# A change to a kernel

A Trainium2 kernel in raw Bass. Each change is traced through the code before it is run; then its result is given, and at the end why.

## The inputs

From the reference program:

~~~python
D_MODEL = 1024
BATCH = 1
SEQ = 2048
DEPTH = 2
DEC_BATCH = 8
DEC_SEQ = 1
PAST_LEN = 4096
PAGE_SIZE = 128
HEAD_DIM = 64
GROUP_W = D_MODEL // 4
CONV_W = GROUP_W
CONV_K = 3
RWKV_W = GROUP_W
RWKV_HEADS = RWKV_W // HEAD_DIM
LORA_W = 64
LORA_A = 64
RWKV_SHIFT_W = 3 * RWKV_W + LORA_W + LORA_A
MLA_HEADS = GROUP_W // HEAD_DIM
Q_RANK = 256
KV_RANK = 128
NOPE_DIM = 64
ROPE_DIM = 32
V_DIM = HEAD_DIM
MLA_W = MLA_HEADS * V_DIM
N_MEM = 256
MEM_HEADS = 4
MEM_W = MEM_HEADS * HEAD_DIM
D_MIX = CONV_W + RWKV_W + MLA_W + MEM_W
IN_SPLITS = (CONV_W, CONV_W, CONV_W, CONV_W, RWKV_SHIFT_W, RWKV_W, Q_RANK, KV_RANK, ROPE_DIM, MLA_W, MEM_W, MEM_W)
D_IN = 4 * CONV_W + RWKV_SHIFT_W + RWKV_W + Q_RANK + KV_RANK + ROPE_DIM + MLA_W + 2 * MEM_W
RWKV_SPLITS = (RWKV_W, RWKV_W, RWKV_W, LORA_W, LORA_A)
Q_BLOCK = 128
RMS_EPS = 1e-6
LNX_EPS = 64e-5
ROPE_BASE = 10000.0
DECAY_SCALE = 0.6065306597
MLA_SCALE = (NOPE_DIM + ROPE_DIM) ** -0.5
NEG_INF = -1e30
~~~

The reference program's inputs, by name, type and shape:

~~~text
x_prompt: float32 [1, 2048, 1024]
x_sample: float32 [8, 1, 1024]
cache_ckv: float32 [2, 320, 128, 128]
cache_krope: float32 [2, 320, 128, 32]
cache_mem_k: float32 [2, 8, 256, 4, 64]
cache_mem_v: float32 [2, 8, 256, 4, 64]
state_conv: float32 [2, 8, 2, 256]
state_rwkv_shift: float32 [2, 8, 896]
state_rwkv: float32 [2, 8, 4, 64, 64]
page_table: int32 [8, 32]
mem_prompt: float32 [1, 256, 1024]
pre_norm_g: float32 [2, 1024]
post_norm_g: float32 [2, 1024]
w_in: float32 [2, 1024, 3360]
w_out: float32 [2, 1024, 1024]
conv_w: float32 [2, 3, 256]
rwkv_mu: float32 [2, 896]
rwkv_w0: float32 [2, 256]
rwkv_w2: float32 [2, 64, 256]
rwkv_a0: float32 [2, 256]
rwkv_a2: float32 [2, 64, 256]
rwkv_k_k: float32 [2, 256]
rwkv_k_a: float32 [2, 256]
rwkv_r_k: float32 [2, 4, 64]
rwkv_lnx_g: float32 [2, 256]
rwkv_lnx_b: float32 [2, 256]
mla_q_norm_g: float32 [2, 256]
mla_w_uq: float32 [2, 256, 384]
mla_kv_norm_g: float32 [2, 128]
mla_w_uk: float32 [2, 128, 4, 64]
mla_w_uv: float32 [2, 128, 4, 64]
mem_norm_g: float32 [2, 1024]
w_mem_k: float32 [2, 1024, 256]
w_mem_v: float32 [2, 1024, 256]
~~~

## The kernel

This version passes the check below. Parts that the changes do not touch are left out, as marked.

~~~python
from contextlib import ExitStack
import concourse.bass as bass
import numpy as np
from concourse import mybir
F32 = mybir.dt.float32
BF16 = mybir.dt.bfloat16
I32 = mybir.dt.int32
ALU = mybir.AluOpType
ACT = mybir.ActivationFunctionType
AX = mybir.AxisListType.X
MULT, ADD, SUB, POW, MAX, MIN = ALU.mult, ALU.add, ALU.subtract, ALU.pow, ALU.max, ALU.min
P = 128
D = 1024
KD = D // P
L = 2
S = 2048
NS = 8
T = 256
NB = S // T
IT = NB + 1
C = 64
HD = 64
NH = 4
PAST, PAGE, NPHYS = 4096, 128, 320
NPG = PAST // PAGE
R, RD, NOPE = 128, 32, 64
NM = 256
KC = 512
DECAY = 0.6065306597
EPS, LN_EPS = 1e-6, 64e-5
MLA_SCALE = (NOPE + RD) ** -0.5
MEM_SCALE = HD ** -0.5
NEG = -1e30
STEPS = sum((b // 2 + 1) * 8 for b in range(NB))
GROUPS = [("wlal", 1792, 128), ("k", 1280, 256), ("r", 1024, 256), ("v", 1536, 256), ("ckv", 2432, 192),
# ... lines 36 to 91 left out
    def __init__(self, l, block, m=None, e=None):
        self.m, self.e = m, e
        self.l, self.block, self.prompt = l, block, block is not None
        self.px = l * IT + block + 1 if self.prompt else l * IT
        self.ot = l * IT + (block if self.prompt else NB)
# ... lines 97 to 102 left out
        self.steps = 0
        self.turns = self.prompt and block + 1 < NB
class Sig:
    def __init__(self, ctx, nc, name, n, base=0):
        self.h, self.n, self.base = ctx.enter_context(nc.semaphore(name)), n, base
    def at(self, it, k):
        return it * self.n + (k + self.base)
def build_program(nc, a):
    ctx = ExitStack()
    with ctx:
        def sb(name, shape, dt=F32):
            return ctx.enter_context(nc.sbuf_tensor(name, shape, dt))
        begun = []
        def sig(name, n, base=0):
            s = Sig(ctx, nc, name, n, base)
            if base:
                begun.append(s)
            return s
# ... lines 121 to 126 left out
        mix = sb("mix", [P, 8, T])
        pr = sb("pr", [P, 7, T + 1])
        halo = sb("halo", [P, 7])
        qd = sb("qd", [P, 2, T])
        ckr = sb("ckr", [P, T])
        krr = sb("krr", [RD, T])
# ... lines 133 to 139 stand in the diff
        wukn = sb("wukn", [P, 256])
        wukT = sb("wukT", [64, NH, R])
        wuv = sb("wuv", [P, 256])
        w2a2 = sb("w2a2", [P, 256])
        vecrow = sb("vecrow", [NVEC, P])
        vec = sb("vec", [P, NVEC])
# ... lines 146 to 155 stand in the diff
        KR = sb("KR", [P, 2, 2, 2, P])
# ... lines 157 to 159 left out
        X0 = sb("X0", [P, 2, P]); SA = sb("SA", [P, 2, P]); BD = sb("BD", [P, 2, HD]); Sd = sb("Sd", [P, 2, HD])
        qr = sb("qr", [NOPE + RD, NH, T])
# ... lines 162 to 181 stand in the diff
        An = [flat3(OO)[:, i * 256:(i + 1) * 256].rearrange("p (h t) -> p h t", h=NH) for i in (0, 1)]
        Om = [flat3(OO)[:, i * 256:(i + 1) * 256].rearrange("p (h t) -> p h t", h=NH) for i in (2, 3)]
        ge = OO[:, 4, 0:64].rearrange("p (i t) -> p i t", i=8)
        sqn = mix[:, 5:8, :]
# ... lines 186 to 198 stand in the diff
        shn = Q96f[0:NS, 0:896]
        cvn = qr[0:2 * NS, 0, :]
        memx = hT[:, :, :].rearrange("p k t -> p (k t)")[:, 0:2 * D].rearrange("p (j d) -> p j d", j=2)
# ... lines 202 to 226 left out
        def mx(B):
            return mix if B.prompt else smix
        ident, bones, ones = K("ident"), K("bones"), K("ones")
# ... lines 230 to 276 left out
        s_ql = sig("latent_queries_done", 1)
# ... lines 278 to 291 stand in the diff
        s_ntr = sig("rwkv_natural_ready", 4)
# ... lines 293 to 306 left out
        s_sur = sig("state_updated", 4)
        s_y = sig("rwkv_out_done", 4)
        s_yr = sig("rwkv_out_read", 4)
# ... lines 310 to 312 left out
        s_lvr = sig("rwkv_group_done", 1)
# ... lines 314 to 325 stand in the diff
        s_mx = sig("mem_max_ready", 2)
# ... lines 327 to 373 left out
        def prompt_loop(eng, body, l):
# ... lines 375 to 390 stand in the diff
                sp.sem_inc(s.h, 1)
# ... lines 392 to 394 left out
            for l in range(L):
                sl = bass.ds(l, 1)
                count = [0]
                def put(dst, src):
                    sp.dma_start(dst, src).then_inc(s_lw.h, 16)
# ... lines 400 to 402 left out
                def rows(name, src):
                    n = dict(VECS)[name]
                    sp.dma_start(vecrow[VOFF[name]:VOFF[name] + n, :], src.rearrange("a (n p) -> (a n) p", p=P)).then_inc(s_lvl.h, 16)
# ... lines 406 to 424 left out
                def load_x(px, tok):
                    sp.wait_ge(s_xn.h, s_xn.at(px, 0))
                    src = xres[sl, bass.ds(tok, T), :].rearrange("a (t p) d -> p (a t) d", p=P)
# ... lines 428 to 485 left out
                def prompt_block(B, m, e):
# ... lines 487 to 498 left out
                    src = xres[sl, bass.ds(B.tok, T), :].rearrange("a (t p) d -> p (a t) d", p=P)
# ... lines 500 to 531 left out
        def _(pe):
            def mm(out, lhsT, rhs, start=True, stop=True):
                return pe.matmul(out, lhsT, rhs, start=start, stop=stop, skip_group_check=True)
            def tr(out, in_, w):
                return pe.transpose(out, in_, ident[0:w, 0:w])
# ... lines 537 to 543 left out
            def turn_x(px, j, k=1, bank=6):
                if j and bank == 6:
                    pe.wait_ge(s_hT.h, s_hT.at(px, j))
                pe.wait_ge(s_xn.h, s_xn.at(px, j + k))
# ... lines 548 to 550 left out
            def halves(bank, n, parts=P):
                return PP[bank][0:parts, :].rearrange("p (a t) -> p a t", a=2)[:, :, 0:n]
            def tile(B, t, k0=0, k1=KD):
                g, i, c, f = TILES[t]
                bank = tile_bank(t)
                if k0 == 0:
# ... lines 557 to 561 left out
                        pe.wait_ge(s_pa.h, s_pa.at(B.ip, t - 3))
# ... lines 563 to 573 stand in the diff
                        pe.wait_ge(s_pa.h, s_pa.at(B.ip, t - 1))
# ... lines 575 to 589 left out
            def rest(B, n):
                for s in range(B.steps, B.steps + n):
# ... lines 592 to 608 left out
                    elif s < 32:
# ... lines 610 to 613 left out
                        if s % 2 == 0:
                            tr(PP[7][:, j * P:(j + 1) * P], ckr[:, j * P:(j + 1) * P], P)
                        else:
# ... lines 617 to 624 stand in the diff
                key_norms(B)
# ... lines 626 to 630 left out
            def lora(B):
                pe.wait_ge(s_of.h, s_of.at(B.ot if B.prompt else B.l * IT + 1, 0))
# ... lines 633 to 638 left out
            def key_norms(B):
                pe.wait_ge(s_sq.h, s_sq.at(B.it, 1))
                mm(halves(6, B.n), bones, T2[:, :, 0:B.n]).then_inc(s_sqd.h, 1)
# ... lines 642 to 666 left out
            def latents(B):
                w = min(B.n, P)
                pe.wait_ge(s_qla.h, s_qla.at(B.it, 1))
                pe.wait_ge(s_krr.h, s_krr.at(B.it, 1))
# ... lines 671 to 677 stand in the diff
                bonus(B)
# ... lines 679 to 755 left out
                for j in range(2):
                    for c in range(2):
# ... lines 758 to 789 left out
                        for p in range(2):
                            for h in range(2):
                                o = PP[4 + c][half(h), p * 64:(p + 1) * 64]
                                mm(o, nats[j][half(c), p, 0, half(h)], gram[j][half(c), 2 * p + h, 2, :], False, False)
# ... lines 794 to 858 stand in the diff
                    q = slice(64 * h, 64 * h + 64)
# ... lines 860 to 862 left out
            def memory(B):
                def turn(j):
                    pe.wait_ge(s_mn.h, s_mn.at(B.ip, j + 1))
                    b0 = 6 * j
                    for q in range(4):
                        for t in range(2):
                            last = tr(PP[b0 + q // 2][:, (q % 2) * T + t * P:(q % 2) * T + (t + 1) * P],
                                      Pm[j][:, q, t * P:(t + 1) * P], P)
                    last.then_inc(s_mt.h, 1)
                def values(j):
                    if j == 0:
                        pe.wait_ge(s_rw.h, s_rw.at(B.it, 2))
                    pe.wait_ge(s_mtr.h, s_mtr.at(B.ip, j + 1))
                    for h in range(2):
                        for p in range(2):
                            for t in range(2):
                                last = mm(PP[2][64 * h:64 * h + 64, p * T + j * P:p * T + (j + 1) * P],
                                          memV[:, t, (2 * p + h) * 64:(2 * p + h) * 64 + 64],
                                          PTm[j][:, h, 2 * p + t, :], t == 0, t == 1)
                    return last
# ... lines 883 to 885 left out
                values(1).then_inc(s_mo.h, 1)
            def group_norm(B, part):
                if part == 0:
                    if B.prompt:
                        pe.wait_ge(s_yr.h, s_yr.at(B.ip, 4))
# ... lines 891 to 897 stand in the diff
                    mm(halves(2, B.n), bones, T2[:, :, 0:B.n]).then_inc(s_lv.h, 1)
            def project_out(B):
# ... lines 900 to 902 left out
                pe.wait_ge(s_mix.h, s_mix.at(B.ot, 1))
                if B.prompt:
                    pe.wait_ge(s_uvr.h, s_uvr.at(B.ip, 1))
# ... lines 906 to 966 left out
                def scores(half):
                    pe.wait_ge(s_dtr.h, s_dtr.at(n, 10 if half else 5))
                    out = [PP[7][32 * j:32 * j + 32, half * P:(half + 1) * P] for j in range(4)]
                    for c in range(4):
                        for j in range(4):
                            mm(out[j], QLz[:, 32 * c:32 * c + 32], kTs[j][:, c * P:(c + 1) * P], c == 0, False)
                    for j in range(4):
                        last = mm(out[j], QRz[:, b, :], krT[half][:, j * P:(j + 1) * P], False, True)
                    last.then_inc(s_ds.h, 1)
                def values():
                    pe.wait_ge(s_dxe.h, s_dxe.at(n, 1))
                    pe.wait_ge(s_dml.h, s_dml.at(n, 32))
                    mm(PP[7][:, 384:396], ones, sd[:, 52:64])
                    for p in range(2):
                        for t in range(2):
                            mm(PP[7][:, 400 + 2 * p:402 + 2 * p], dmv[:, t, p * P:(p + 1) * P], sd[:, 56 + 4 * t + 2 * p:58 + 4 * t + 2 * p],
                               t == 0, t == 1)
                    for c in range(32):
                        j = c % 4
                        last = mm(PP[7][32 * j:32 * j + NH, 256:384], Pb[:, 4 * c:4 * c + 4], pieces[c // 8][:, (c % 8) * P:(c % 8 + 1) * P],
                                  c < 4, c >= 28)
                    last.then_inc(s_dv.h, 1)
# ... lines 989 to 1080 left out
        def _(v):
            def drain():
                v.drain()
            def scalars(ap, n):
                return ap.unsqueeze(2).broadcast_to([ap.shape[0], ap.shape[1], n])
# ... lines 1086 to 1096 left out
            def halves(bank, n, parts=P):
                return PP[bank][0:parts, :].rearrange("p (a t) -> p a t", a=2)[:, :, 0:n]
# ... lines 1099 to 1285 left out
            def rwkv_chunks(B):
# ... lines 1287 to 1328 left out
                for j in range(2):
                    for c in range(2):
# ... lines 1331 to 1349 left out
                        last.then_inc(s_sur.h, 1)
                        drain()
            def centre(B):
                n = B.n
                y = yy[:, :, 0:n]
# ... lines 1355 to 1360 stand in the diff
                v.wait_ge(s_lv.h, s_lv.at(B.it, 1))
                v.tensor_scalar(T1[:, :, 0:n], halves(2, n), 1.0 / HD, LN_EPS, MULT, ADD).then_inc(s_rw.h, 1)
            def rwkv_finish(B):
# ... lines 1364 to 1372 left out
                drain()
# ... lines 1374 to 1434 stand in the diff
                for h in range(2):
                    v.tensor_reduce(top[:, 2 * h:2 * h + 2], halves(6 * j + h, T), AX, MAX)
                drain()
                v.tensor_scalar(neg, top, -MEM_SCALE, None, MULT).then_inc(s_mx.h, 1)
            def memory_norm(B, j):
                _, _, total, inv = mst[j]
# ... lines 1441 to 1444 left out
            def memory_out(B):
                v.wait_ge(s_mo.h, s_mo.at(B.ip, 1))
                v.scalar_tensor_tensor(mix[:, 6:8, :], mix[:, 6:8, :], 0.5, halves(2, T), MULT, MULT).then_inc(s_mix.h, 1)
# ... lines 1448 to 1517 left out
            def sample_queries(l):
# ... lines 1519 to 1525 left out
                src = PP[4][:, 0:32].rearrange("p (h b) -> p b h", h=NH)
# ... lines 1527 to 1575 left out
            def sample_memory(l):
                v.reciprocal(msum[:, :, :, :].rearrange("p b a h -> p (b a h)"), msum[:, :, :, :].rearrange("p b a h -> p (b a h)"))
                drain()
                for h in range(2):
# ... lines 1580 to 1583 left out
                    mm_ = smix[H, 6:8, 0:NS].rearrange("p a b -> p b a")
                    last = v.scalar_tensor_tensor(mm_, mm_, 0.5, t4, MULT, MULT)
# ... lines 1586 to 1592 stand in the diff
            v.memset(QLz[:, :], 0.0)
# ... lines 1594 to 1596 left out
            for l in range(L):
# ... lines 1598 to 1605 left out
                v.wait_ge(s_mem["kv"].h, s_mem["kv"].at(l, 2))
# ... lines 1607 to 1632 left out
                    drain()
# ... lines 1634 to 1640 stand in the diff
                    centre(B)
# ... lines 1642 to 1683 left out
        def _(act):
# ... lines 1685 to 1691 left out
            for l in range(L):
                sl, sn = bass.ds(l, 1), bass.ds(l + 1, 1)
                def squares(sums, it, tiles, w, k):
                    for j in range(tiles):
                        act.activation(junk[0:w, j * D:(j + 1) * D], memx[0:w, j, :], ACT.Square, accum_out=st[0:w, j:j + 1]).then_inc(sums.h, k)
                act.wait_ge(s_mtl.h, s_mtl.at(l, 16))
                squares(s_mem["ss"], l, 2, P, 1)
                def memory_out():
                    act.wait_ge(s_mem["kvr"].h, s_mem["kvr"].at(l, 1))
# ... lines 1701 to 1707 stand in the diff
                            act.drain()
                        act.activation(out[:, 0:D], xin[:, j, :], ACT.Square, accum_out=st[:, j:j + 1]).then_inc(s_ss.h, 2 // tiles)
                    act.drain()
                def normalise(px, j, k=1):
                    if j:
                        act.wait_ge(s_xt.h, s_xt.at(px, j))
                    act.wait_ge(s_xr.h, s_xr.at(px, j + k))
                    act.mul(xn[:, :], xin[:, j, :], st[:, 4 + j:5 + j]).then_inc(s_xn.h, k)
                def take_h(px, j, cols, k=1, bank=6):
                    act.wait_ge(s_xt.h, s_xt.at(px, j + k))
# ... lines 1718 to 1723 left out
                def take_tile(B, t, o):
                    f = TILES[t][3]
                    bank = tile_bank(t)
# ... lines 1727 to 1732 left out
                def begin(B):
# ... lines 1734 to 1736 left out
                    def take(name):
                        for t, (g, i, c, f) in enumerate(TILES):
                            if GROUPS[g][0] != name:
                                continue
                            if name == "ckv":
                                o = ckr[:, 0:n] if i == 0 else krr[:, 0:n]
                            elif name in ("wlal", "k", "r", "v"):
                                o = dst[name][:, i, 1:1 + n]
                            else:
                                o = dst[name][:, i, 0:n]
                            if B.prompt:
                                take_tile(B, t, o)
                                if B.block:
                                    decode(B.unit, t)
                            else:
                                if f == 64:
                                    act.activation(krp[:, 0:n], sproj[RD:2 * RD, t, :], ACT.Copy)
                                act.activation(o, sproj[0:o.shape[0], t, :], ACT.Copy).then_inc(s_pas.h, 1)
                    def halves(bank, m, parts=P):
                        return PP[bank][0:parts, :].rearrange("p (a t) -> p a t", a=2)[:, :, 0:m]
                    def tanh():
                        act.wait_ge(s_shift.h, s_shift.at(it, 1))
                        act.activation(pr[0:64, 6, 1:1 + n], pr[0:64, 6, 1:1 + n], ACT.Tanh).then_inc(s_th.h, 1)
# ... lines 1760 to 1769 left out
                    for p in range(2):
                        act.activation(sw[:, p, 0:n], halves(4, n)[:, p, :], ACT.Tanh, bias=nvec[:, p:p + 1], scale=0.5)
                        last = act.activation(aa[:, p, 0:n], halves(5, n)[:, p, :], ACT.Tanh, bias=nvec[:, 2 + p:3 + p], scale=0.5)
                    last.then_inc(s_lor.h, 1)
                    take("qd")
                    act.wait_ge(s_sg.h, s_sg.at(it, 1))
                    act.activation(eP[:, :, 0:n], Ls[:, :, 0:n], ACT.Exp, scale=-DECAY)
                    if B.prompt:
                        act.activation(eN[:, :, :], Ls[:, :, :], ACT.Exp, scale=DECAY)
# ... lines 1779 to 1805 left out
                def decode(n, t):
# ... lines 1807 to 1832 left out
                    elif t == 9:
# ... lines 1834 to 1836 left out
                        for h in range(NH):
                            act.activation(pb[:, :, :, h], sc[:, :, h:16:NH], ACT.Exp, bias=sd[:, 28 + h:29 + h], scale=MLA_SCALE,
                                           accum_out=sd[:, 52 + h:53 + h])
# ... lines 1840 to 1846 left out
                def finish(B):
                    it, w = B.ot, min(B.n, P)
                    act.wait_ge(s_wou.h, s_wou.at(it, KD))
                    for j in range(B.tiles):
                        for i in range(2):
                            last = act.activation(junk[0:w, (2 * j + i) * 512:(2 * j + i + 1) * 512], PP[4 + 2 * j + i][0:w, :], ACT.Square,
                                                  accum_out=st[0:w, 8 + 2 * j + i:9 + 2 * j + i])
# ... lines 1854 to 1860 left out
                def block(B, m, e):
# ... lines 1862 to 1882 left out
                    def rwkv_out(n):
                        act.wait_ge(s_y.h, s_y.at(ip, n + 1))
                        if n == 0:
                            act.wait_ge(s_cv.h, s_cv.at(ip, 1))
                        act.activation(yy[:, :, n * 64:(n + 1) * 64], PP[4 + n % 2][:, 0:P].rearrange("p (a t) -> p a t", a=2), ACT.Copy).then_inc(s_yr.h, 1)
                    def gate(x, g):
                        act.drain()
                        act.activation(g[:, :, :], x, ACT.Tanh, scale=0.5).then_inc(s_ge.h, 1)
# ... lines 1891 to 1901 left out
                    for h in range(2):
                        last = act.activation(keysT[0:NOPE, h:h + 3:2, bass.ds(B.tok, T)],
                                              PP[6][64 * h:64 * h + 64, :].rearrange("p (a t) -> p a t", a=2), ACT.Copy)
# ... lines 1905 to 1916 stand in the diff
                    take_tile(B, 20, aa[:, 1, :])
                    gate(aa[:, :, :], sw)
                    if B.turns:
                        sum_squares(B.px + 1)
# ... lines 1921 to 1961 stand in the diff
                            last = act.activation(Pm[j][:, q, :], PP[6 * j + q // 2][:, (q % 2) * T:(q % 2) * T + T], ACT.Exp,
                                                  bias=mst[j][1][:, q:q + 1], scale=MEM_SCALE, accum_out=mst[j][2][:, q:q + 1])
# ... lines 1964 to 1994 left out
                px = l * IT
# ... lines 1996 to 2020 left out
        def _(pool):
# ... lines 2022 to 2114 left out
~~~

## The check

Each version is built for the chip and then run in the instruction-level simulator with its race detector on. The run must end, and the outputs must be finite and agree with the reference within bounds. A version can fail by a data race, a semaphore race, a deadlock, NaN or inf, wrong values, a read of memory that it has not written, or a refusal by the build. The simulator fills memory that was never written with NaN and refuses most reads of bytes that still belong to an earlier tile.

## Change 1, to the kernel above

~~~diff
--- before.py
+++ after.py
@@ -133,7 +133,7 @@
         mq = sb("mq", [P, 2, T])
         cxs = sb("cxs", [P, 2, T])
         u = sb("u", [P, 2, T + 2])
-        kv = sb("kv", [P, 8192 + 2048])
+        kv = sb("kv", [P, 8192 + 4096])
         memKT = sb("memKT", [P, 2, NM])
         memV = sb("memV", [P, 2, 256])
         wuq = sb("wuq", [P, 2, NH, P])
@@ -146,10 +146,9 @@
         postg = sb("postg", [P, D])
         cs = sb("cs", [NOPE + RD, 2, T])
         xin = sb("xin", [P, 2, D])
-        xn = sb("xn", [P, D])
         st = sb("st", [P, 48])
         T12 = sb("T12", [P, 4, T]); T1, T2 = T12[:, 0:2, :], T12[:, 2:4, :]
-        sw = sb("sw", [P, 2, T]); aa = sb("aa", [P, 2, T])
+        swaa = sb("swaa", [P, 4, T]); sw, aa = swaa[:, 0:2, :], swaa[:, 2:4, :]
         Ls = sb("Ls", [P, 2, T]); eP = sb("eP", [P, 2, T]); Bp = sb("Bp", [P, 2, T]); Kt = sb("Kt", [P, 2, T])
         bon = sb("bon", [P, 2, T])
         T3 = sb("T3", [P, 2, T])
@@ -162,20 +161,21 @@
         Q96 = sb("Q96", [NOPE + RD, NH, T])
         ql = sb("ql", [P, NH, NS]); qr2 = sb("qr2", [RD, NH, NS])
         Sm = sb("Sm", [P, 2, KC]); PT = sb("PT", [P, 2, 4, P]); OO = sb("OO", [P, 8, P]);
-        ml = sb("ml", [P, 6, 8])
+        ml = sb("ml", [P, 96]); mm4 = sb("mm4", [P, 4, 4])
         shs = sb("shs", [P, 7, NS]); cvs = sb("cvs", [P, 2, NS, 2]); raw = sb("raw", [P, 7, NS])
         nvec = sb("nvec", [P, 4])
-        cko = sb("cko", [NS, P]); kro = sb("kro", [P, 2, RD])
+        kro = sb("kro", [P, 2, RD])
         sns = sb("sns", [P, NS, NH])
         smix = sb("smix", [P, 8, NS]); sck = sb("sck", [P, NS]); smq = sb("smq", [P, 2, NS])
         QRz = sb("QRz", [P, NS, 32]); QLz = sb("QLz", [P, 4 * 36]); dav4 = sb("dav4", [P, P])
         mval = sb("mval", [P, NS, 2, 2]); msum = sb("msum", [P, NS, 2, 2]); sOT = sb("sOT", [P, NH, NS])
         sd = sb("sd", [P, 72]); dmx = sb("dmx", [8, 16]); fin = sb("fin", [P, 48])
         pgi = sb("pgi", [P, NS], I32); pgf = sb("pgf", [P, NS]); idf = sb("idf", [P, 5, NS])
-        idc = sb("idc", [P, 5, NS], I32); zerof = sb("zerof", [P, 32]); mhalf = sb("mhalf", [P, 1])
+        idc = sb("idc", [P, 5, NS], I32); zerof = sb("zerof", [P, 1]); mhalf = sb("mhalf", [P, 1])
         PP = [ctx.enter_context(nc.psum_tensor(f"bank{i}", [P, 512], F32)) for i in range(8)]
         keysT = kv[0:NOPE + RD, 0:8192].rearrange("p (h s) -> p h s", h=NH)
-        ckvN = kv[:, 8192:10240].rearrange("p (t r) -> p t r", r=R)
+        vals = kv[:, 8192:12288].rearrange("p (t c) -> p t c", c=256)
+        xn = swaa[:, :, :].rearrange("p a t -> p (a t)")
         heads = lambda t: t[:, :, :].rearrange("p a t -> p (a t)").rearrange("p (h t) -> p h t", t=P)
         flat3 = lambda t: t[:, :, :].rearrange("p a t -> p (a t)")
         flat4 = lambda t: t[:, :, :, :].rearrange("p a b t -> p (a b t)")
@@ -186,13 +186,21 @@
         yy = cxs
         Pm = [Sm[:, :, :].rearrange("p a (b t) -> p (a b) t", b=2), OO[:, :, :].rearrange("p (q b) t -> p q (b t)", b=2)]
         PTm = [PT, XX[:, :, :, :].rearrange("p h a t -> p (h a t)").rearrange("p (q i t) -> p q i t", q=2, i=4)]
-        mst = [[st[:, 16 + 4 * i:20 + 4 * i] for i in range(4)], [ml[:, i, 0:4] for i in range(4)]]
+        mst = [[st[:, 16 + 4 * i:20 + 4 * i] for i in range(4)], [mm4[:, i, :] for i in range(4)]]
         Qs = [flat4(PT)[:, i * 256:(i + 1) * 256].rearrange("p (h t) -> p h t", h=NH) for i in range(2)]
         XI = [flat4(XX)[:, i * 512:(i + 1) * 512].rearrange("p (k h t) -> p k h t", k=2, h=NH) for i in range(2)]
         gram = [flat4(G)[:, i * 768:(i + 1) * 768].rearrange("p (h k t) -> p h k t", h=NH, k=3) for i in range(2)]
         nats = [nat, flat3(T12)[:, 0:768].rearrange("p (a k t) -> p a k t", a=2, k=3)]
         eN, eK = (OO[:, 4 * i:4 * i + 4, :].rearrange("p a t -> p (a t)").rearrange("p (i t) -> p i t", i=2) for i in range(2))
+        cko = flat3(Sd)[0:NS, :]
         OT = XX[:, :, :, :].rearrange("p h a t -> p h (a t)")
+        ckvN = qd[:, 0, :].rearrange("p (t r) -> p t r", r=R)
+        tmax, rmax, rneg = ml[:, 0:32].rearrange("p (r k) -> p r k", k=4), ml[:, 32:40], ml[:, 40:48]
+        psum, rsum, rinv = ml[:, 48:80].rearrange("p (r k) -> p r k", k=4), ml[:, 80:88], ml[:, 88:96]
+        inv64 = T3[:, :, :].rearrange("p a (b d) -> p (a b) d", d=64)
+        whole = lambda t: t[:, :, :].rearrange("p a (b q) -> p a b q", b=2)
+        PTe = [[whole(t) for t in (T1, T2, T3, eP)],
+               [pr[:, 2 * i:2 * i + 2, 1:1 + T].rearrange("p a (b q) -> p a b q", b=2) for i in range(3)] + [whole(Ls)]]
         junk = mix[:, :, :].rearrange("p k t -> p (k t)")
         Q96f = Q96[:, :, :].rearrange("p h t -> p (h t)")
         fst = Q96f[:, 0:5 * P]
@@ -278,14 +286,14 @@
         s_qla = sig("latent_queries_read", 1)
         s_qlr = sig("sample_queries_rotated", 1)
         s_kc = sig("rotary_columns_copied", 1)
-        s_kr = sig("latents_turned", 1)
-        s_krt = sig("turned_latents_read", 1)
+        s_kr = sig("latents_turned", 2)
+        s_krt = sig("turned_latents_read", 2)
         s_krr = sig("keys_rotated", 1)
         s_kvd = sig("latents_cached", 1, base=1)
         s_coe = sig("sample_latent_rows_read", 1)
         s_ge = sig("gate_tanh_ready", 4)
         s_ges = sig("sample_gate_tanh_ready", 1)
-        s_an = sig("running_max_ready", STEPS)
+        s_an = sig("row_max_ready", 8)
         s_co = sig("latents_written", 32, base=1)
         s_rt = sig("rwkv_operands_ready", 1)
         s_nt = sig("rwkv_transposed", 2)
@@ -314,12 +322,10 @@
         s_as = sig("scores_done", STEPS)
         s_ae = sig("probs_ready", STEPS)
         s_at = sig("probs_transposed", STEPS, base=1)
-        s_ar = sig("probs_transposed_read", STEPS)
-        s_av = sig("values_summed", STEPS, base=1)
-        s_ao = sig("values_read", STEPS, base=1)
-        s_on = sig("attention_normalised", 1)
-        s_ot = sig("attention_transposed", 1)
-        s_otr = sig("attention_transposed_read", 1)
+        s_ar = [sig("even_head_probs_turned_read", STEPS // 2), sig("odd_head_probs_turned_read", STEPS // 2)]
+        s_av = sig("values_summed", STEPS // 2, base=1)
+        s_on = sig("inverse_sums_ready", 1)
+        s_otr = sig("sample_attention_ready", 1)
         s_uv = sig("attention_projected", 1)
         s_uvr = sig("attention_gated", 1)
         s_ms = sig("mem_scores_done", 2)
@@ -375,16 +381,23 @@
             for m in range(NB // 2):
                 for e in range(2):
                     body(Block(l, m * 2 + e, m, e), m, e)
-        def chunk_width(B, kc, s):
-            return min(KC, (2 * B.block + s // NH + 1) * P - kc * KC)
-        def score_bank(s):
-            return (0, 1, 6, 7)[s % 4]
+        def chunk_of(c, m):
+            row, kc = c // (m + 1), c % (m + 1)
+            return row, kc, row // 4, row // 2 % 2, row % 2
+        def chunk_width(B, c, m):
+            _, kc, _, j, _ = chunk_of(c, m)
+            return min(KC, (2 * B.block + j + 1) * P - kc * KC)
+        def copies_of(c, m):
+            row, kc, _, _, _ = chunk_of(c, m)
+            return row // 2 * (m + 1) + kc
+        def score_bank(c):
+            return (0, 1, 6, 7, 5)[c % 5]
         def tile_bank(t):
             return t % 4 if t < 15 else 6 + (t - 15) % 2 if t < 25 else 3
         def steps_before(l, m, e):
             return l * STEPS + (m + e) * (m + 1) * 8
-        def steps_done(B):
-            return steps_before(B.l, B.m, B.e) + (B.m + 1) * 8
+        def pairs_done(B):
+            return (steps_before(B.l, B.m, B.e) + (B.m + 1) * 8) // 2
         @blk.sync
         def _(sp):
             for s in begun:
@@ -563,11 +576,11 @@
                     elif t == 15:
                         pe.wait_ge(s_rw.h, s_rw.at(B.it, 1))
                     elif t == 19:
-                        pe.wait_ge(s_qla.h, s_qla.at(B.it, 1))
+                        pe.wait_ge(s_krt.h, s_krt.at(B.ip, 2))
                     elif t == 20:
                         pe.wait_ge(s_krt.h, s_krt.at(B.ip, 1))
                     elif t == 25:
-                        pe.wait_ge(s_ar.h, steps_done(B))
+                        pe.wait_ge(s_ar[1].h, pairs_done(B))
                     elif t == 26:
                         pe.wait_ge(s_pa.h, s_pa.at(B.ip, t))
                     elif t > 16:
@@ -617,8 +630,14 @@
                             q = tr(PP[7][:, T + j * RD:T + (j + 1) * RD], krr[:, j * P:(j + 1) * P], RD)
                         if s == 31:
                             q.then_inc(s_kr.h, 1)
+                    elif s < 34:
+                        if s == 32:
+                            pe.wait_ge(s_qla.h, s_qla.at(B.it, 1))
+                        q = mm(PP[6][:, (s - 32) * T:(s - 31) * T], ckr[:, (s - 32) * P:(s - 31) * P], wuv[:, :])
+                        if s == 33:
+                            q.then_inc(s_kr.h, 1)
                     else:
-                        tile(B, 19 + (s - 32) // 8, s % 8, s % 8 + 1)
+                        tile(B, 19 + (s - 34) // 8, (s - 34) % 8, (s - 34) % 8 + 1)
                 B.steps += n
             def sample_begin(B):
                 lora(B)
@@ -671,7 +690,7 @@
                 for j in range(B.tiles):
                     tr(PP[5][0:w, j * P:j * P + P], ckr[:, j * P:j * P + w], P)
                     last = tr(PP[6][0:w, j * RD:(j + 1) * RD], krr[:, j * P:j * P + w], RD)
-                last.then_inc(s_kr.h, 1)
+                last.then_inc(s_kr.h, 2)
             def rwkv_chunks(B):
                 ip = B.ip
                 pe.wait_ge(s_pa.h, s_pa.at(ip, 15))
@@ -794,65 +813,67 @@
                                 last = mm(o, SA[half(c), p, half(h)], gram[j][half(c), 2 * p + h, 0, :], False, True)
                         last.then_inc(s_y.h, 1)
                         rest(B, 2)
-                rest(B, 80 - B.steps)
+                rest(B, 82 - B.steps)
             def attention(B, l, m, e):
-                n0 = steps_before(l, m, e)
-                def scores(kc, s):
-                    kc, s = kc + s // 8, s % 8
-                    h, j, w = s % NH, s // NH, chunk_width(B, kc, s)
-                    mm(PP[score_bank(s)][:, 0:w], Q96[:, h, j * P:(j + 1) * P],
-                       keysT[:, h, kc * KC:kc * KC + w]).then_inc(s_as.h, 1)
-                def turn(kc, s):
-                    kc, s = kc + s // 8, s % 8
-                    pe.wait_ge(s_ae.h, n0 + (kc * 8 + (s + 1)))
-                    if kc * 8 + s >= 2:
-                        pe.wait_ge(s_ar.h, n0 + (kc * 8 + (s - 1)))
-                    for i in range(chunk_width(B, kc, s) // P):
-                        last = tr(PP[2 + s % 2][:, i * P:(i + 1) * P], Sm[:, s % 2, i * P:(i + 1) * P], P)
+                n0, n = steps_before(l, m, e), 8 * (m + 1)
+                def scores(c):
+                    _, kc, p, j, h = chunk_of(c, m)
+                    w = chunk_width(B, c, m)
+                    mm(PP[score_bank(c)][:, 0:w], Q96[:, 2 * p + h, j * P:(j + 1) * P],
+                       keysT[:, 2 * p + h, kc * KC:kc * KC + w]).then_inc(s_as.h, 1)
+                def turn(c):
+                    pe.wait_ge(s_ae.h, n0 + c + 1)
+                    if c >= 2:
+                        pe.wait_ge(s_ar[chunk_of(c - 2, m)[4]].h, n0 // 2 + copies_of(c - 2, m) + 1)
+                    for i in range(chunk_width(B, c, m) // P):
+                        last = tr(PP[2 + c % 2][:, i * P:(i + 1) * P], Sm[:, c % 2, i * P:(i + 1) * P], P)
                     last.then_inc(s_at.h, 1)
-                def values(kc, s):
-                    pe.wait_ge(s_ar.h, n0 + (kc * 8 + (s + 1)))
-                    pe.wait_ge(s_ao.h, n0 + (kc * 8 + max(s - 1, 0) + s_ao.base))
-                    k = chunk_width(B, kc, s) // P
+                def values(c):
+                    _, kc, p, j, h = chunk_of(c, m)
+                    if h == 0:
+                        return
+                    x = copies_of(c, m)
+                    pe.wait_ge(s_ar[0].h, n0 // 2 + x + 1)
+                    pe.wait_ge(s_ar[1].h, n0 // 2 + x + 1)
+                    even, odd = PTe[(2 * p + j) % 2][kc], PT[:, x % 2, :, :]
+                    k = chunk_width(B, c, m) // P
+                    o = slice((2 * p + j) * P, (2 * p + j + 1) * P)
                     for i in range(k):
-                        last = mm(PP[4 + s % 2][:, 0:R], PT[:, s % 2, i, :], ckvN[:, kc * 4 + i, :],
-                                  i == 0, i == k - 1)
+                        first, final = kc == 0 and i == 0, kc == m and i == k - 1
+                        v = vals[:, kc * 4 + i, 2 * p * HD:(2 * p + 2) * HD]
+                        mm(PP[4][0:HD, o], v[:, 0:HD], even[:, i // 2, i % 2, :], first, final)
+                        last = mm(PP[4][HD:P, o], v[:, HD:P], odd[:, i, :], first, final)
                     last.then_inc(s_av.h, 1)
-                def step(kc, ahead):
-                    for s in range(8):
-                        if s + 1 < 8 or ahead:
-                            turn(kc, s + 1)
-                        if s + 4 < 8 or ahead:
-                            scores(kc, s + 4)
-                        values(kc, s)
                 pe.wait_ge(s_kvd.h, s_kvd.at(B.it, 1))
-                pe.wait_ge(s_qla.h, s_qla.at(B.it, 1))
-                pe.wait_ge(s_krt.h, s_krt.at(B.ip, 1))
+                pe.wait_ge(s_krt.h, s_krt.at(B.ip, 2))
                 pe.wait_ge(s_pa.h, s_pa.at(B.ip, NTILES - 2))
-                for s in range(4):
-                    scores(0, s)
-                turn(0, 0)
-                for kc in range(m + 1):
-                    step(kc, kc < m)
+                pe.wait_ge(s_yr.h, s_yr.at(B.ip, 4))
+                for c in range(5):
+                    scores(c)
+                for c in range(n):
+                    turn(c)
+                    if c + 5 < n:
+                        scores(c + 5)
+                    if c:
+                        values(c - 1)
+                values(n - 1)
             def attention_out(B):
                 if B.prompt:
                     memory_scores(B, 0)
                     memory_scores(B, 1)
                     group_norm(B, 0)
+                    tile(B, 25)
                     pe.wait_ge(s_on.h, s_on.at(B.ip, 1))
-                    for j in range(2):
-                        for h in range(NH):
-                            last = tr(PP[4 + j][:, h * P:(h + 1) * P], OO[:, j * NH + h, :], P)
-                    last.then_inc(s_ot.h, 1)
-                    tile(B, 25)
-                pe.wait_ge(s_otr.h, s_otr.at(B.ot, 1))
-                for h in range(NH):
-                    last = mm(PP[4 + h // 2][64 * (h % 2):64 * (h % 2) + 64, 0:B.n], wuv[:, 64 * h:64 * h + 64],
-                              (OT if B.prompt else sOT)[:, h, 0:B.n])
-                last.then_inc(s_uv.h, 1)
-                if B.prompt:
+                    for i in range(4):
+                        last = mm(PP[5][:, i * P:(i + 1) * P], inv64[:, 2 * i:2 * i + 2, :], ident)
+                    last.then_inc(s_uv.h, 1)
                     group_norm(B, 1)
                     tile(B, 26)
+                    return
+                pe.wait_ge(s_otr.h, s_otr.at(B.l, 1))
+                for h in range(NH):
+                    last = mm(PP[4 + h // 2][64 * (h % 2):64 * (h % 2) + 64, 0:B.n], wuv[:, 64 * h:64 * h + 64], sOT[:, h, 0:B.n])
+                last.then_inc(s_uv.h, 1)
             def memory_scores(B, j):
                 J = slice(j * P, (j + 1) * P)
                 for h in range(2):
@@ -891,7 +912,8 @@
                     else:
                         pe.wait_ge(s_sy.h, s_sy.at(B.l, 1))
                     if B.prompt:
-                        pe.wait_ge(s_ar.h, steps_done(B))
+                        pe.wait_ge(s_ar[0].h, pairs_done(B))
+                        pe.wait_ge(s_ar[1].h, pairs_done(B))
                     mm(halves(2, B.n), bones, yy[:, :, 0:B.n]).then_inc(s_lm.h, 1)
                 else:
                     pe.wait_ge(s_lc.h, s_lc.at(B.it, 1))
@@ -1355,6 +1377,8 @@
                 v.wait_ge(s_lm.h, s_lm.at(B.it, 1))
                 v.scalar_tensor_tensor(y, halves(2, n), -1.0 / HD, y, MULT, ADD)
                 drain()
+                if B.prompt:
+                    v.wait_ge(s_av.h, pairs_done(B) + s_av.base)
                 v.tensor_tensor(T2[:, :, 0:n], y, y, MULT).then_inc(s_lc.h, 1)
             def variance(B):
                 n = B.n
@@ -1374,61 +1398,53 @@
                 v.tensor_tensor(y, y, bon[:, :, 0:n], ADD)
                 drain()
                 v.scalar_tensor_tensor(mx(B)[:, 2:4, 0:n], mx(B)[:, 2:4, 0:n], 0.5, y, MULT, MULT).then_inc(s_lvr.h, 1)
-            def attention_begin(B):
-                v.memset(ml[:, 0, :], -NEG)
-                v.memset(ml[:, 1, :], 0.0)
-                drain()
             def attention(B, l, m, e):
-                n0 = steps_before(l, m, e)
-                def masked_max(kc, s):
-                    kc, u = kc + s // 8, s % 8
-                    w, bank = chunk_width(B, kc, u), PP[score_bank(u)]
-                    v.wait_ge(s_as.h, n0 + (kc * 8 + (u + 1)))
+                n0, n = steps_before(l, m, e), 8 * (m + 1)
+                def masked_max(c):
+                    row, kc, _, _, _ = chunk_of(c, m)
+                    w, bank = chunk_width(B, c, m), PP[score_bank(c)]
+                    v.wait_ge(s_as.h, n0 + c + 1)
                     if kc == m:
                         v.tensor_tensor(bank[:, w - P:w], bank[:, w - P:w], fmask[:, :], ADD)
                         drain()
-                    v.tensor_reduce(ml[:, 2, u:u + 1], bank[:, 0:w], AX, MAX)
-                    drain()
-                    v.scalar_tensor_tensor(ml[:, 3, u:u + 1], ml[:, 2, u:u + 1], -MLA_SCALE, ml[:, 0, u:u + 1], MULT, MIN).then_inc(s_an.h, 1)
-                def sums(kc, s):
-                    u = s % 8
-                    v.wait_ge(s_ae.h, n0 + (kc * 8 + (s + 1)))
-                    v.scalar_tensor_tensor(ml[:, 1, u:u + 1], ml[:, 1, u:u + 1], ml[:, 4, u:u + 1], ml[:, 5, u:u + 1], MULT, ADD)
-                    v.tensor_copy(ml[:, 0, u:u + 1], ml[:, 3, u:u + 1])
-                def accumulate(kc, s):
-                    v.wait_ge(s_av.h, n0 + (kc * 8 + (s + 1) + s_av.base))
-                    if kc == 0:
-                        v.tensor_copy(OO[:, s, :], PP[4 + s % 2][:, 0:R]).then_inc(s_ao.h, 1)
-                    else:
-                        v.scalar_tensor_tensor(OO[:, s, :], OO[:, s, :], ml[:, 4, s:s + 1], PP[4 + s % 2][:, 0:R], MULT, ADD)\
-                            .then_inc(s_ao.h, 1)
-                def step(kc, ahead):
-                    for s in range(8):
-                        if s + 3 < 8 or ahead:
-                            masked_max(kc, s + 3)
-                        if s + 2 < 8 or ahead:
-                            sums(kc, s + 2)
-                        accumulate(kc, s)
-                masked_max(0, 0)
-                masked_max(0, 1)
-                sums(0, 0)
-                masked_max(0, 2)
-                sums(0, 1)
-                drain()
-                for kc in range(m):
-                    step(kc, True)
-                step(m, False)
-                drain()
-                v.reciprocal(ml[:, 2, :], ml[:, 1, :])
-                drain()
-                v.tensor_tensor(OO[:, :, :], OO[:, :, :], scalars(ml[:, 2, :], P), MULT).then_inc(s_on.h, 1)
+                    v.tensor_reduce(tmax[:, row, kc:kc + 1], bank[:, 0:w], AX, MAX)
+                    if kc == m:
+                        drain()
+                        v.tensor_reduce(rmax[:, row:row + 1], tmax[:, row, 0:m + 1], AX, MAX)
+                        drain()
+                        v.tensor_scalar(rneg[:, row:row + 1], rmax[:, row:row + 1], -MLA_SCALE, None, MULT).then_inc(s_an.h, 1)
+                def take_odd(c):
+                    if chunk_of(c, m)[4] == 0:
+                        return
+                    x, k = copies_of(c, m), chunk_width(B, c, m) // P
+                    v.wait_ge(s_at.h, n0 + c + 1 + s_at.base)
+                    if x >= 2:
+                        v.wait_ge(s_av.h, n0 // 2 + x - 1 + s_av.base)
+                    v.tensor_copy(PT[:, x % 2, 0:k, :], PP[2 + c % 2][:, 0:k * P].rearrange("p (a t) -> p a t", a=k)).then_inc(s_ar[1].h, 1)
+                for c in range(5):
+                    masked_max(c)
+                for c in range(n):
+                    take_odd(c)
+                    if c + 5 < n:
+                        masked_max(c + 5)
+                v.wait_ge(s_ae.h, n0 + n)
+                v.tensor_reduce(rsum, psum[:, :, 0:m + 1], AX, ADD)
+                drain()
+                v.reciprocal(rinv, rsum)
+                v.wait_ge(s_av.h, n0 // 2 + 3 * (m + 1) + s_av.base)
+                drain()
+                v.tensor_copy(inv64, scalars(rinv, 64)).then_inc(s_on.h, 1)
             def gate_attention(B):
                 n = B.n
                 v.wait_ge(s_uv.h, s_uv.at(B.ot, 1))
+                if B.prompt:
+                    x = mix[:, 4:6, :]
+                    v.scalar_tensor_tensor(x, x, 0.5, halves(4, n), MULT, MULT)
+                    drain()
+                    v.tensor_tensor(x, x, halves(5, n), MULT).then_inc(s_uvr.h, 1)
+                    return
                 for p in range(2):
-                    last = v.scalar_tensor_tensor(mx(B)[:, 4 + p, 0:n], mx(B)[:, 4 + p, 0:n], 0.5, PP[4 + p][:, 0:n], MULT, MULT)
-                if B.prompt:
-                    last.then_inc(s_uvr.h, 1)
+                    v.scalar_tensor_tensor(smix[:, 4 + p, 0:n], smix[:, 4 + p, 0:n], 0.5, PP[4 + p][:, 0:n], MULT, MULT)
             def memory_max(B, j):
                 top, neg, _, _ = mst[j]
                 v.wait_ge(s_ms.h, s_ms.at(B.ip, j + 1))
@@ -1586,7 +1602,7 @@
                 drain()
                 v.tensor_copy(st[:, 47:48], st[:, 46:47]).then_inc(s_mix.h, 1)
             v.memset(st[:, 40:48], 0.0)
-            v.memset(kv[:, 4096:10240], 0.0)
+            v.memset(kv[:, 4096:12288], 0.0)
             v.memset(X0[:, :, :], 0.0)
             v.memset(SA[:, :, :], 0.0)
             v.memset(QRz[:, :, :], 0.0)
@@ -1634,7 +1650,6 @@
                 def block(B, m, e):
                     rwkv_prepare(B)
                     rwkv_chunks(B)
-                    attention_begin(B)
                     attention(B, l, m, e)
                     memory_max(B, 0)
                     memory_max(B, 1)
@@ -1701,7 +1716,7 @@
                     for j in range(2):
                         act.dma_start(a["mem_k"][sl, j * P:(j + 1) * P, :].rearrange("a m c -> (a m) c"), T1[:, j, :]).then_inc(s_mem["out"].h, 16)
                         act.dma_start(a["mem_v"][sl, j * P:(j + 1) * P, :].rearrange("a m c -> (a m) c"), memV[:, j, :]).then_inc(s_mem["out"].h, 16)
-                def sum_squares(px, tiles=2, out=xn):
+                def sum_squares(px, tiles=2, out=flat3(OO)):
                     act.wait_ge(s_x.h, s_x.at(px, 16))
                     for j in range(tiles):
                         if j:
@@ -1905,12 +1920,14 @@
                     last.then_inc(s_qla.h, 1)
                     act.wait_ge(s_kr.h, s_kr.at(B.it, 1))
                     act.wait_ge(s_co.h, s_co.at(B.it, 0))
-                    act.activation(ckvN[:, bass.ds(B.block * 2, 2), :], PP[7][:, 0:T].rearrange("p (a t) -> p a t", a=2), ACT.Copy)
+                    act.activation(ckvN, PP[7][:, 0:T].rearrange("p (a t) -> p a t", a=2), ACT.Copy)
                     act.activation(kro[:, :, :], PP[7][:, T:T + 2 * RD].rearrange("p (a t) -> p a t", a=2), ACT.Copy).then_inc(s_krt.h, 1)
                     act.wait_ge(s_krt.h, s_krt.at(ip, 1))
-                    for out, src in ((a["ckv"], ckvN[:, bass.ds(B.block * 2, 2), :]), (a["krope"], kro[:, :, :])):
+                    for out, src in ((a["ckv"], ckvN), (a["krope"], kro[:, :, :])):
                         act.dma_start(out[sl, bass.ds(B.tok, T), :].rearrange("a (t p) c -> p (a t) c", p=P), src).then_inc(s_co.h, 16)
                     level(2)
+                    act.wait_ge(s_kr.h, s_kr.at(B.it, 2))
+                    act.activation(vals[:, bass.ds(B.block * 2, 2), :], PP[6][:, :].rearrange("p (a t) -> p a t", a=2), ACT.Copy).then_inc(s_krt.h, 1)
                     level(3)
                     take_tile(B, 19, aa[:, 0, :])
                     level(4)
@@ -1921,41 +1938,48 @@
                     rwkv_out(0)
                     take_tile(B, 21, mix[:, 2, :])
                     rwkv_out(1)
-                    if B.turns:
-                        normalise(B.px + 1, 0)
                     take_tile(B, 22, mix[:, 3, :])
                     gate(mix[:, 2:4, :], Ls)
                     rwkv_out(2)
+                    if B.turns:
+                        act.wait_ge(s_sur.h, s_sur.at(ip, 2))
+                        normalise(B.px + 1, 0)
+                    rwkv_out(3)
                     take_tile(B, 23, mix[:, 4, :])
-                    rwkv_out(3)
                     take_tile(B, 24, mix[:, 5, :])
                     gate(mix[:, 4:6, :], Kt)
                     n0 = steps_before(l, m, e)
-                    def probs(kc, s):
-                        kc, u = kc + s // 8, s % 8
-                        w = chunk_width(B, kc, u)
-                        act.wait_ge(s_an.h, n0 + (kc * 8 + (u + 1)))
-                        act.activation(Sm[:, u % 2, 0:w], PP[score_bank(u)][:, 0:w], ACT.Exp, bias=ml[:, 3, u:u + 1],
-                                       scale=MLA_SCALE, accum_out=ml[:, 5, u:u + 1])
-                        act.activation(ml[:, 4, u:u + 1], ml[:, 0, u:u + 1], ACT.Exp, bias=ml[:, 3, u:u + 1], scale=-1.0).then_inc(s_ae.h, 1)
-                    def take(kc, s):
-                        k = chunk_width(B, kc, s) // P
-                        act.wait_ge(s_at.h, n0 + (kc * 8 + (s + 1) + s_at.base))
-                        act.wait_ge(s_av.h, n0 + (kc * 8 + max(s - 1, 0) + s_av.base))
-                        act.activation(PT[:, s % 2, 0:k, :], PP[2 + s % 2][:, 0:k * P].rearrange("p (a t) -> p a t", a=k), ACT.Copy).then_inc(s_ar.h, 1)
-                    def step(kc, ahead):
-                        for s in range(8):
-                            if s + 1 < 8 or ahead:
-                                probs(kc, s + 1)
-                            take(kc, s)
-                    probs(0, 0)
-                    for kc in range(m):
-                        step(kc, True)
-                    step(m, False)
-                    act.wait_ge(s_ot.h, s_ot.at(ip, 1))
-                    for j in range(2):
-                        last = act.activation(OT[:, :, j * P:(j + 1) * P], PP[4 + j][:, :].rearrange("p (h t) -> p h t", h=NH), ACT.Copy)
-                    last.then_inc(s_otr.h, 1)
+                    def probs(c):
+                        row, kc, _, _, _ = chunk_of(c, m)
+                        w = chunk_width(B, c, m)
+                        act.wait_ge(s_an.h, s_an.at(ip, row + 1))
+                        if c >= 2:
+                            act.wait_ge(s_at.h, n0 + c - 1 + s_at.base)
+                        act.activation(Sm[:, c % 2, 0:w], PP[score_bank(c)][:, 0:w], ACT.Exp, bias=rneg[:, row:row + 1],
+                                       scale=MLA_SCALE, accum_out=psum[:, row, kc:kc + 1]).then_inc(s_ae.h, 1)
+                    def take_even(c):
+                        _, kc, p, j, h = chunk_of(c, m)
+                        if h:
+                            return
+                        x, k = copies_of(c, m), chunk_width(B, c, m) // P
+                        act.wait_ge(s_at.h, n0 + c + 1 + s_at.base)
+                        if 2 * p + j >= 2:
+                            act.wait_ge(s_av.h, n0 // 2 + x - 2 * (m + 1) + 1 + s_av.base)
+                        o, q = PTe[(2 * p + j) % 2][kc], PP[2 + c % 2][:, 0:k * P].rearrange("p (a t) -> p a t", t=P)
+                        if k == 1:
+                            last = act.activation(o[:, 0, 0, :], PP[2 + c % 2][:, 0:P], ACT.Copy)
+                        elif k == 3:
+                            act.activation(o[:, 0, :, :], q[:, 0:2, :], ACT.Copy)
+                            last = act.activation(o[:, 1, 0, :], q[:, 2, :], ACT.Copy)
+                        else:
+                            last = act.activation(o[:, 0:k // 2, :, :], q.rearrange("p (a b) t -> p a b t", b=2), ACT.Copy)
+                        last.then_inc(s_ar[0].h, 1)
+                    n = 8 * (m + 1)
+                    probs(0)
+                    for c in range(n):
+                        if c + 1 < n:
+                            probs(c + 1)
+                        take_even(c)
                     for j in range(2):
                         act.wait_ge(s_mx.h, s_mx.at(ip, j + 1))
                         for q in range(4):
~~~

### Trace

**Step 1. Hunks in order.**
- `kv` grows by 2048 fp32 columns. `xn` becomes a view of the new `swaa`, which holds `sw` and `aa`.
- `ml` becomes 96 columns; `mm4` is new. `cko` moves into `Sd`, and `zerof` shrinks to one column.
- `vals` replaces the cached `ckvN`; the new `ckvN` is `qd[:, 0, :]`. New views: `inv64` on T3, and `PTe` on T1, T2, T3, eP, pr and Ls.
- Semaphores: `s_kr` and `s_krt` count 2, `s_an` counts 8, `s_ar` splits in two, `s_av` counts pairs; `s_ao` and `s_ot` go.
- Helpers: chunks run row by row, and score banks are 0, 1, 6, 7, 5.
- PE: value projection into bank 6, 82 rest steps, new `attention` and `attention_out`.
- Vector: row maxima, odd copies, inverse sums, the gate, and a `centre` wait.
- ACT: squares go to OO, `ckvN` and `vals` are copied, `normalise` moves, `probs` and `take_even` are new.

**Step 2. Does the column growth fit?** In bytes per partition: kv +8192, xn -4096, ml and mm4 +256, cko -512, zerof -124. The net is +3716. The full total cannot be formed, because allocations are left out.

**Step 3. Chunk order and widths.** For m=0, e=0, n=8: c=0 is row 0, width 128; c=2 is row 2, j=1, width 256. For m=3, e=1: row = c//4, and kc=3 gives (15-12)*128=384 for j=0 and 512 for j=1. `rmax` is reduced at kc=m over `tmax[:, row, 0:m+1]`, with a drain on each side. Each exp then uses the full row's maximum, so no rescaling is needed.

**Step 4. Can the five score banks deadlock or collide?** `scores(c+5)` reuses the bank of c after `turn(c)` has waited `s_ae >= n0+c+1`. That exp followed `s_an`, hence the row's vector reads. A row needs at most four chunks and five are in flight. At m=3, c=3, `probs(4)` needs maxima 4 to 7; `scores(7)` follows `turn(2)`, and `masked_max(7)` follows `take_odd(2)`. None of these needs `probs(4)`. Bank 5 is first overwritten after `s_yr` 4, and banks 6 and 7 after `s_pa` at `NTILES - 2`.

**Step 5. Turned probabilities.** `turn(c)` waits for the reader of c-2, chosen by that chunk's parity. For m=1, c=4 follows c=2, an odd row with copy 0, so it waits `s_ar[1] >= n0//2+1`. `take_odd` at x=2 waits `s_av >= n0//2+1+base`, so values of x=0 are finished. `take_even` at m=3, x=8 waits for x-8+1=1 pair, which releases PTe[0][0]. `Sm` is guarded by `s_at` at c-1. These ranges are ordered.

**Step 6. PSUM accumulation in bank 4.** The even head writes partitions 0-63 and the odd head 64-127. The page on PSUM in the Trainium skill says that a starting matmul clears only bits, over the bank and the quadrants it writes. Column groups run one after another; group i+1 starts after group i ends, so the finished data remain. The accumulation is sound.

**Step 7. Normalisation.** `inv64` overwrites T3, which is PTe[0][2]. The vector waits `3 * (m + 1)` pairs, which covers the third group; the fourth uses PTe[1]. The matmul with `ident` gives partition 64*h+d and column 128*(2p+j), matching bank 4. The gate reads banks 4 and 5 in separate instructions with a drain between, so neither has two PSUM tensor inputs.

**Step 8. T2 and late banks.** `centre` waits all `s_av` pairs before writing T2. Tile 25 uses bank 3, last used by c=n-1, an odd head; `s_ar[1]` covers it. Group norm in bank 2 waits on both lists.

**Step 9. Values projection.** Steps 32-33 wait `s_qla`, write bank 6 with [128 tokens, 256], and increment `s_kr`. ACT waits the second count and copies two 256-column tiles to `vals`. Tile 19 waits `s_krt` 2 before it reuses bank 6. The sample side adds 2 at once, keeping `s_kr.at` aligned. Rest calls inside the level phase are left out, so whether step 33 comes before the PE wait for level 3 cannot be closed.

**Step 10. `xn` over `sw` and `aa`.** `rwkv_out(0)` waits `s_cv`, and the new `s_sur` wait at 2 precedes `normalise`. The convolution's gate reads are in left-out lines; the printed waits suggest they come before this. The squares into OO follow level(4) and tile 20; the last reads of An and Om are also left out. No fault can be stated for either.

**Step 11. `cko` over `Sd`.** The next prompt block waits `s_co.at(B.it,0)` before `s_krt` 1. PE waits that count before tile 20. That plausibly orders the sample DMA before Vector's state writes, although the final link is left out.

**Step 12. Who releases `qd` after the latent DMA?** In block b, ACT writes `ckvN`, now `qd[:, 0, :]`, waits `s_krt` 1, and starts `act.dma_start(out..., src).then_inc(s_co.h, 16)`. The DMA reads the 256 columns of `qd[:, 0, :]`. Previously the source was a separate slot of `kv` for each block of a layer, so from one block to the next only `kro` needed the `s_co` wait.

In block b+1, `begin` executes `take("qd")`, which writes `dst[name][:, i, 0:n]`; i=0 is the same bytes. That comes before the printed `act.wait_ge(s_co.h, s_co.at(B.it, 0))`, which stands just before the next `ckvN` copy. With it = k, at(k,0)=32k+1, so this wait is the one that covers block b's DMAs, and it is met after `qd` has been overwritten.

**Step 13. Does another path order them?** `s_ql`, `s_qla` and `s_krt` report engine work, not the DMA's completion. The DMA page of the Trainium skill says that only the full completion count shows that a transfer has finished; issue on the ACT queue orders nothing for a later ACT write. The diff adds no `s_co` wait in `begin`. Left-out lines could hold one, but the late `s_co` wait for `kro` would then be redundant. The time gap is long, so the values would probably be right, but the accesses are unordered.

**Step 14. Weighing.** The attention pipeline, its banks and its counts hold. The earliest printed fault is the DMA read of `qd[:, 0, :]` in block 0 against the `take("qd")` write in block 1 of the same layer. Unseen rest counts leave a smaller chance of a deadlock, and unseen waits leave a chance of a pass. The forecast is a data race report.

Verdict before the run: it fails with a data race (chance of passing: 40 in 100).

### Result

The version failed with a data race.

~~~text
RaceCondition: Single-core race (core 0)
WRITE(qd) without proper synchronization with prior op READ(qd) that updates latents_written to 17, but this WRITE only waited on latents_written >= 0. The prior op is SDMA packets on HWDGE queue of Activation (qActDynamicHW) engines 0,1,2,3,4,5,6,7,8,9,10,11,12,13,14,15 (#9 on engine 0).
Prior Instruction I-29247 : ACT DMACopy wait:S[turned_latents_read]>=1 out=[dt.float32@out_ckv_set:[[128, 128], [16384, 2], [1, 128]]] in=[dt.float32@qd_set:[[512, 128], [128, 2], [1, 128]]] queue=qActDynamicHW mode=Copy oob_is_err=True cce_op=AluOpType.bypass single_packet=False ant_dge_precooked=True  update:S[latents_written]+=16
Current Instruction I-29411 : ACT Activation out=[dt.float32@qd_set:[[512, 128], [1, 8]]] in=[dt.float32@sproj_set+72:[[216, 128], [1, 8]], 0, 1, 0] func=ActivationFunctionType.Copy  update:S[sample_projection_read]++1
~~~

## Trying a fix

Step 12 found this fault. The read, `I-29247`, brings `latents_written` to 17; the write, `I-29411`, waited only for 0. Its eight columns from `sproj` make it the sample's `take("qd")`, ahead of block 1's. The repair waits for both DMAs before either write.

~~~diff
--- before.py
+++ after.py
@@ -1787,4 +1787,5 @@
                         last = act.activation(aa[:, p, 0:n], halves(5, n)[:, p, :], ACT.Tanh, bias=nvec[:, 2 + p:3 + p], scale=0.5)
                     last.then_inc(s_lor.h, 1)
+                    act.wait_ge(s_co.h, s_co.at(B.it, 0))
                     take("qd")
                     act.wait_ge(s_sg.h, s_sg.at(it, 1))
~~~

For the sample after block 0 in layer 0 the wait is for 33: the base of 1 and two DMAs of 16. Later prompt blocks get the same cover, and layer 0's first block passes on the base. Block 1 now waits early for the sample's DMAs; if they are issued only after later work, a deadlock follows, which is unlikely. A second race over `Sd`, `OO` or `swaa` may have been hidden, so the chance stays moderate. Chance of passing: 66 in 100.

The patched version passed the check.

The run confirms that the added wait in `begin` removes the reported race and that no deadlock or second fault followed in the check; it was not run on a chip. The patch cures the fault and keeps the new place of `ckvN`. The 33 rests on `B.it`, set in left-out lines. ACT gives up refilling `qd` while earlier latent DMAs are in flight. A wait for the next count after the gate into `Kt` could be another place; it was not run.

## Why change 1 failed

The rule comes from the Trainium skill's DMA page: issue order does not complete a DMA, so a later engine write to its source must be ordered after the DMA's completion, even when that engine issued the DMA; here that takes a wait for the full completion count. Before the change, each block's source was its own slot of `kv`, `ckvN[:, bass.ds(B.block * 2, 2), :]`, which `take("qd")` never touches. A chip could send overwritten latents to the output; not run.

The trace in hindsight. The forecast was right. Step 12 decided it.

Step 14 is false in its pair: "write in block 1 of the same layer". The sample pass meets the race first, after block 0's DMA. Whether block 1's write was also unordered after block 0's DMA rests on left-out sample lines.

Step 13 left a hidden wait open; the message settles that none covered this pair. Its "values would probably be right" is a guess. Steps 9, 10 and 11 rest in part on left-out lines; the patched version keeps the lines that they question, and the check found no fault there.

To carry over. When a DMA's source is moved into a buffer that later phases refill, find every later write to those bytes, the sample pass's included, and check that each is ordered after the DMA's completion, here by a wait for its full completion count. A DMA write that stands behind the read in the same ring needs no such wait.
